# A change to a kernel

A Trainium2 kernel in Tile. Each change is traced through the code before it is run; then its result is given, and at the end why.

## The inputs

From the reference program:

~~~python
D_MODEL = 1024
BATCH = 1
SEQ = 256
DEPTH = 2
GRID_W = 64
CTX_LEN = 256
HEAD_DIM = 64
ROPE_THETA = 10000.0
A_HEADS = 6
A_KV_HEADS = 2
B_CH = 256
CONV_W = 31
C_HEADS = 6
C_KV_HEADS = 2
WINDOW = 128
BLOCK = 128
A_Q = A_HEADS * HEAD_DIM
A_KV = A_KV_HEADS * HEAD_DIM
C_Q = C_HEADS * HEAD_DIM
C_KV = C_KV_HEADS * HEAD_DIM
D_MIX = A_Q + B_CH + C_Q
D_IN = A_Q + 2 * A_KV + 2 * B_CH + C_Q + 2 * C_KV
N_GROUPS = 4
EXPERTS_PER_GROUP = 8
N_EXPERTS = N_GROUPS * EXPERTS_PER_GROUP
TOP_K = 2
D_EXPERT = 512
MOE_CHUNK = 256
N_MOD = 6
EPS = 1e-6
ATTN_SCALE = HEAD_DIM ** -0.5
kernel_name = "hymba_diffusion_hybrid_hmoe"
_drawn_inputs = setup_inputs
def setup_inputs(seed: int = 0) -> dict:
    key = jax.random.key(seed)
    ks = jax.random.split(key, 32)
    f32 = jnp.float32
    def nrm(k, shape, scale):
        return jax.random.normal(k, shape, f32) * scale
    D = D_MODEL
    return {
        "x": nrm(ks[0], (BATCH, SEQ, D), 1.0),
        "c": nrm(ks[1], (BATCH, D), 1.0),
        "ctx": nrm(ks[2], (BATCH, CTX_LEN, D), 1.0),
        "c_ctx": nrm(ks[3], (D,), 1.0),
        "norm1_g": 1.0 + nrm(ks[4], (DEPTH, D), 0.05),
        "norm2_g": 1.0 + nrm(ks[5], (DEPTH, D), 0.05),
        "w_mod": nrm(ks[6], (DEPTH, D, N_MOD * D), 0.5 * D ** -0.5),
        "b_mod": nrm(ks[7], (DEPTH, N_MOD * D), 0.02),
        "w_in": nrm(ks[8], (DEPTH, D, D_IN), D ** -0.5),
        "q_norm_g": 1.0 + nrm(ks[9], (DEPTH, HEAD_DIM), 0.05),
        "k_norm_g": 1.0 + nrm(ks[10], (DEPTH, HEAD_DIM), 0.05),
        "conv_w": nrm(ks[11], (DEPTH, CONV_W, 1, B_CH), CONV_W ** -0.5),
        "conv_b": nrm(ks[12], (DEPTH, B_CH), 0.02),
        "conv_ln_g": 1.0 + nrm(ks[13], (DEPTH, B_CH), 0.05),
        "conv_ln_b": nrm(ks[14], (DEPTH, B_CH), 0.02),
        "sink": nrm(ks[15], (DEPTH, C_HEADS), 0.5),
        "w_out": nrm(ks[16], (DEPTH, D_MIX, D), D_MIX ** -0.5),
        "w_group": nrm(ks[17], (DEPTH, D, N_GROUPS), D ** -0.5),
        "b_group": nrm(ks[18], (DEPTH, N_GROUPS), 0.01),
        "w_expert": nrm(ks[19], (DEPTH, D, N_EXPERTS), D ** -0.5),
        "b_expert": nrm(ks[20], (DEPTH, N_EXPERTS), 0.01),
        "w_gate": nrm(ks[21], (DEPTH, N_EXPERTS, D, D_EXPERT), D ** -0.5),
        "w_up": nrm(ks[22], (DEPTH, N_EXPERTS, D, D_EXPERT), D ** -0.5),
        "w_down": nrm(ks[23], (DEPTH, N_EXPERTS, D_EXPERT, D), D_EXPERT ** -0.5),
        "final_g": 1.0 + nrm(ks[24], (D,), 0.05),
    }
def setup_inputs(seed=0):
    import zlib
    import numpy as np
    out = dict(_drawn_inputs(seed))
    spreads = {}
    factors = {'norm1_g': 4.501,
     'q_norm_g': 8.0,
     'k_norm_g': 8.0,
     'conv_b': 7.155,
     'conv_ln_g': 4.529,
     'conv_ln_b': 8.0,
     'sink': 8.0,
     'b_group': 5.672,
     'b_expert': 5.447}
    for name, (base, spread) in spreads.items():
        noise = np.random.default_rng([zlib.crc32(name.encode()), seed]).standard_normal(out[name].shape)
        drawn = base * np.exp(spread * noise) if base else spread * noise
        out[name] = __import__('jax').numpy.asarray(drawn.astype(out[name].dtype))
    for name, factor in factors.items():
        out[name] = (out[name] * factor).astype(out[name].dtype)
    return out
~~~

## The kernel

This version passes the check below. Parts that the changes do not touch are left out, as marked.

~~~python
from contextlib import ExitStack
import numpy as np
import concourse.bass as bass
import concourse.tile as tile
from concourse import mybir
from concourse.bass import ds
from concourse._compat import with_exitstack
F32 = mybir.dt.float32
F32R = mybir.dt.float32r
BF = mybir.dt.bfloat16
I32 = mybir.dt.int32
AF = mybir.ActivationFunctionType
# ... lines 13 to 16 left out
D = 1024
KC = D // 128
# ... lines 19 to 30 left out
def trunk(ctx: ExitStack, tc: tile.TileContext, t_in, rope, out, cfg):
    nc = tc.nc
    pe, ve, sc, gp, sp = nc.tensor, nc.vector, nc.scalar, nc.gpsimd, nc.sync
    (x_d, c_d, ctx_d, cctx_d, n1_d, n2_d, wmod_d, bmod_d, win_d, qg_d, kg_d, cw_d, cb_d, lg_d, lb_d,
     sink_d, wout_d, wgrp_d, bgrp_d, wexp_d, bexp_d, wgate_d, wup_d, wdown_d, fg_d) = t_in
    ring = ctx.enter_context(tc.tile_pool(name="ring", bufs=1))
    per = ctx.enter_context(tc.tile_pool(name="per", bufs=1))
    sm = ctx.enter_context(tc.tile_pool(name="sm", bufs=2))
    rt = ctx.enter_context(tc.tile_pool(name="rt", bufs=1))
    k4 = ctx.enter_context(tc.tile_pool(name="k4", bufs=cfg["k4"]))
    k2 = {t: ctx.enter_context(tc.tile_pool(name="k2" + t, bufs=n)) for t, n in cfg["k2"].items() if t != "a"}
    ps2 = ctx.enter_context(tc.tile_pool(name="ps2", bufs=2, space=PSUM))
    ps1 = ctx.enter_context(tc.tile_pool(name="ps1", bufs=4, space=PSUM))
# ... lines 44 to 46 left out
    def K2(name, shape=(128, 512), dt=F32, tag="t"):
        t = k2[tag].tile([shape[0], 256 if tag == "m" else 512], dt, tag="k2" + tag, name=name)
        n = int(np.prod(shape[1:]))
        t = t[:, :n]
        if len(shape) == 3:
            t = t.rearrange("p (a b) -> p a b", a=shape[1])
        elif len(shape) == 4:
            t = t.rearrange("p (a b c) -> p a b c", a=shape[1], b=shape[2])
        return t
# ... lines 56 to 58 left out
        return ps1.tile([128, 512], dt, tag="p1", name=name)
    turn = [0]
    def slot(name):
        turn[0] += 1
        return ring.tile([128, 2048], F32, tag=f"ring{turn[0] % cfg['ring']}", name=name)
# ... lines 64 to 78 left out
    def load_rows_two(srcs, name):
        vs = [slot(name).rearrange("p (k f) -> p k f", f=512) for _ in srcs]
# ... lines 81 to 84 left out
    def load_two(srcs, name):
        vs = [slot(name).rearrange("p (k f) -> p k f", f=512) for _ in srcs]
# ... lines 87 to 147 left out
    for i in range(4):
# ... lines 149 to 151 left out
        xtok.append(t)
# ... lines 153 to 176 left out
    def sqrt_table(after):
        sc.activation(sm.tile([128, 1], F32, name="warm"), after[:, 0:1], AF.Sqrt, scale=0.0)
    csil = K2("csil", (16, 128))
    sc.activation(csil, vec0, AF.Silu)
    sqrt_table(ident)
    pv = P1("pv0")
    pe.transpose(pv[:, 0:16], csil, ident[:16, :16])
    scT = per.tile([128, KC, 32], F32, name="scT")
# ... lines 185 to 190 left out
    xT = per.tile([128, KC, 512], F32, name="xT")
    ssq0 = per.tile([128, 4], F32, name="ssq0")
    for i in range(4):
        scr = K4("sqs")
        sc.activation(scr, xtok[i], AF.Square, accum_out=ssq0[:, i:i + 1])
        pt = P2("xt")
        for k in range(KC):
# ... lines 198 to 213 left out
    mod = [per.tile([128, 6, KC, 2], F32, name=f"mod{l}") for l in range(DEPTH)]
    amod = [per.tile([128, 2, KC, 2], F32, name=f"amod{l}") for l in range(DEPTH)]
    pick = ident.rearrange("p (q r) -> p q r", r=32)[:, :, 0:2]
    def mod_load(l, m, c0, nc, load=load_k):
        f = 128 * nc
        nr = (1024 if load is load_k4 else 2048) // f * 128
        ws = [load(wmod_d[l][nr * a:nr * a + nr, 1024 * m + 128 * c0:1024 * m + 128 * c0 + f], "wm") for a in range(D // nr)]
        b = max(nc // 4, 1)
        n, nq = 128 * b, nc // b
        def compute(two=False, eng=gp, between=None, p=None):
# ... lines 224 to 226 left out
            for k in range(KC * nq // 4):
                for q in range(4):
                    kq = k + q // nq * 4
                    c = q % nq * n
                    pe.matmul(p[0][32 * q:32 * q + 32], scT[:, kq, :], ws[128 * kq // nr][:, kq % (nr // 128), c:c + n],
                              start=k == 0, stop=k == KC * nq // 4 - 1)
# ... lines 233 to 257 left out
    def fill(two=False):
        if todo:
            f = mod_load(*todo.pop(0), 0, 8)
            with tc.high_priority(offset=-cfg["fpri"]):
                f(two)
    def finish_mods(l, m):
        while todo and todo[0] <= (l, m):
            fill()
# ... lines 266 to 280 left out
    def modulate(l, r):
# ... lines 282 to 287 left out
        def mul(k):
            if k % 2 == 0:
                hs.append(K4("hT", (128, 2, 512), F32R))
                ls.append(K4("hL", (128, 2, 512), F32R))
# ... lines 292 to 300 left out
        def shift(k):
            t = ts.pop(k)
# ... lines 303 to 314 left out
    class Splits:
        def __init__(self, w, n, chunks=range(KC), ahead=2, tag="w"):
            self.w, self.n, self.todo, self.made, self.tag = w, n, list(chunks), [], tag
            for _ in range(ahead):
                self.more()
        def more(self):
            if self.todo:
                self.made.append(split_w(self.w(self.todo.pop(0)), self.n, "w", self.tag))
        def next(self):
            self.more()
            return self.made.pop(0)
    def cfg_eng(key):
        pool = cfg.get(key, "v")
# ... lines 328 to 367 left out
    def layer(l):
        last = l == DEPTH - 1
        NT = 2 if last else 4
        N = 128 * NT
# ... lines 372 to 376 left out
        wr = rt.tile([128, KC, 64], F32, name="wr")
# ... lines 378 to 384 left out
        def load_kv(j):
            if j % 2 == 0:
                wkv.append(slot("wkv").rearrange("p (k f) -> p k f", f=512))
# ... lines 388 to 391 left out
        def load_u(j):
            wu.append(load_k4(w[256 * j:256 * j + 256, 640:1152], "wU"))
        first = []
        if l > 0:
            early = mod_load(*todo.pop(0), 0, 8)
# ... lines 397 to 406 left out
        k2["a"] = conv_pools.enter_context(tc.tile_pool(name=f"k2a{l}", bufs=cfg["k2"]["a"]))
# ... lines 408 to 411 left out
        def gate(m, pa, pb):
            sg = K2("sg")
            sc.activation(sg[:, :N], pb, AF.Sigmoid)
            ve.tensor_tensor(gpad[:, m, :NS, PAD:PAD + SEQ], pa.rearrange("p (s t) -> p s t", t=SEQ),
                             sg[:, :N].rearrange("p (s t) -> p s t", t=SEQ), op=OP.mult)
# ... lines 417 to 424 left out
        def product_u(pu, k, parts):
            for b in range(2):
                for n, (ww, hh) in enumerate(passes(k, *parts)):
                    pe.matmul(pu[:, b], ww[:, 128 * b:128 * b + 128], hh(k, 0, N), start=k == 0 and n == 0,
                              stop=k == KC - 1 and n == 2)
        if l > 0:
            h_mul(0)
            h_scale(0)
            ws = Splits(wKV, 512)
            trans.close()
            with tc.high_priority(offset=-cfg["fpri"]):
# ... lines 436 to 438 left out
        pk = [P1("pkv") for _ in range(4)]
        muls = list(range(l, KC))
        def mul_to(k):
            while muls and muls[0] <= k:
                h_mul(muls.pop(0))
        cf = cfg["fill"][l]
        cv = cfg["cv"][l]
        def product_kv(k, wh, wl, tiles=range(4)):
            for i in tiles:
                for n, (ww, hh) in enumerate(passes(k, wh, wl)):
                    pe.matmul(pk[i], hh(k, 128 * i, 128), ww, start=k == 0 and n == 0, stop=k == KC - 1 and n == 2)
            if l > 0 and k in cf[0]:
                fill(True)
        order = ExitStack()
        if l == 0:
# ... lines 454 to 473 left out
            for k in range(0, KC, 2):
# ... lines 475 to 477 left out
                if k + 2 < KC:
# ... lines 479 to 487 left out
        else:
            for k in range(KC):
                if k + 1 < KC:
# ... lines 491 to 493 left out
                product_kv(k, *ws.next())
# ... lines 495 to 501 left out
        for i in range(4):
# ... lines 503 to 506 left out
            kns.append(kn)
        todo_steps = []
        ca = K4("ca", (128, 2, 512))
        def tap(m, t):
            a = ca[:, m, :N].rearrange("p (s t) -> p s t", t=SEQ)
# ... lines 512 to 522 left out
        def between(k):
            n = phase[0]
            with tc.manual_schedule(engines={ET.DVE}):
                for _ in range(cfg["st"][l][n][k]):
                    if todo_steps:
                        todo_steps.pop(0)()
                conv(cv[n][k])
            if k in cf[1 + n]:
                fill(n == 2)
        def project_q(g):
            if g == 0:
                t2 = [P2("pq") for _ in range(NS)]
# ... lines 535 to 538 left out
            ws = Splits(wQ, 384)
            for k in range(KC):
                wh, wl = ws.next()
                for i in range(NT):
                    for n, (ww, hh) in enumerate(passes(k, wh, wl)):
                        pe.matmul(pq[i], hh(k, 128 * i, 128), ww, start=k == 0 and n == 0, stop=k == KC - 1 and n == 2)
                between(k)
            return pq
        kH = [K4("kH", (128, 2, 512), F32R) for _ in range(2)]
        kL = [K4("kL", (128, 2, 512), F32R) for _ in range(2)]
# ... lines 549 to 572 left out
        dsts = [[K4("qT", (128, 2, 512), F32R) for _ in range(3)] for _ in range(2)]
# ... lines 574 to 597 left out
        def gated_unit():
            if l == 0:
                pu = P2("pu")
                parts = [split_u(k, 1) for k in range(2)]
                for k in range(KC):
                    if k + 2 < KC:
                        parts.append(split_u(k + 2, 1))
# ... lines 605 to 608 left out
            ws = Splits(load_1024(w[:, 640:1152], "wU"), 512)
            pu = P2("pu")
            pu = [pu[:, o // 2, N * (o % 2):N * (o % 2) + N] for o in range(4)]
            for k in range(KC):
                wh, wl = ws.next()
                for o in range(4):
                    for n, (ww, hh) in enumerate(passes(k, wh, wl)):
                        pe.matmul(pu[o], ww[:, 128 * o:128 * o + 128], hh(k, 0, N), start=k == 0 and n == 0 and o % 2 == 0,
                                  stop=k == KC - 1 and n == 2 and o % 2 == 1)
# ... lines 618 to 620 left out
        def first_queries():
            pqs.append(project_q(0))
            for i in range(NT):
                qn = K2("qn", (128, 6, 64))
                sc.copy(qn, heads_of(pqs[0][i]))
                q0.append(qn)
            todo_steps.extend([query_rstd] + [lambda i=i: query_tile(0, i, phase[0] == 2) for i in range(NT)])
        todo_steps += [key_rstd] + [lambda i=i: key_tile(i, phase[0] == 2) for i in range(4)]
        for f in (gated_unit, first_queries) if cfg["u1"][l] else (first_queries, gated_unit):
            f()
            phase[0] += 1
        pqs.append(project_q(1))
# ... lines 633 to 635 left out
        def conv_norm():
            p = P1("cm")
            for m in range(2):
                pe.matmul(p[:, :N], onesc, ca[:, m, :N], start=m == 0, stop=m == 1)
            sq2 = K2("csq")
            for m in range(2):
                ve.tensor_tensor(ca[:, m, :N], ca[:, m, :N], p[:, :N], op=OP.subtract)
            q = K2("csq1")
            sc.activation(sq2[:, :N], ca[:, 0, :N], AF.Square)
            sc.activation(q[:, :N], ca[:, 1, :N], AF.Square)
            ve.tensor_tensor(sq2[:, :N], sq2[:, :N], q[:, :N], op=OP.add)
            sums.append(sq2)
            r = rstd(sum_squares(NT, "css"), NT, 256, f"cn{NT}")
            pr = P1("cr")
            row_bcast(pr, r, NT)
            for m in range(2):
                ve.tensor_tensor(ca[:, m, :N], ca[:, m, :N], pr[:, :N], op=OP.mult)
                y = K2("cy")
                sc.activation(y[:, :N], ca[:, m, :N], AF.Silu, bias=vb[:, 8 + 2 * l + m:9 + 2 * l + m],
                              scale=vb[:, 4 + 2 * l + m:5 + 2 * l + m])
                sc.copy(cH[:, m, :N], y[:, :N])
                ve.tensor_tensor(cL[:, m, :N], y[:, :N], cH[:, m, :N].bitcast(F32), op=OP.subtract)
            sqrt_table(y)
# ... lines 659 to 725 left out
        for g in range(2):
            for j in range(3):
                for i in range(2 if last else 3):
                    unit(g, j, i)
                    if later:
                        later.pop(0)()
                    n += 1
                    if n in cf[4]:
                        fill()
        conv_norm()
        conv_pools.close()
        def mixed(c):
            if c in (3, 4):
                return cH[:, c - 3, :N], cL[:, c - 3, :N]
            g, j = c // 5, c % 5
            return qT[g](j, 0, N), qT[g](3 + j, 0, N)
        def chunked(a):
            return a.rearrange("t (a p k) -> t a k p", a=2, k=4)
        def bcast_row(m, s, name, of=lambda a: a):
            t = K4(name)
            p = P2(name)
            for k in range(KC):
# ... lines 748 to 752 left out
        def router_bias():
            p = P1("pcb")
            for k in range(KC):
                pe.matmul(p[0:2, :64], mod[l][:, 3, k, :], wr[:, k, :], start=k == 0, stop=k == KC - 1)
# ... lines 757 to 768 left out
        def load_wo(oh):
            t = [slot("wo").rearrange("p (c f) -> p c f", f=512) for _ in range(2)]
# ... lines 771 to 788 left out
        def residual(o, po):
# ... lines 790 to 792 left out
            q = sq_[o] = square(o, N)
            if 0 < o < KC - 2:
                gp.tensor_tensor(sq_[0][:, :N], sq_[0][:, :N], q[:, :N], op=OP.add)
            if o % 2 == 0:
                uT.append(K4("uT", (128, 2, 512)))
# ... lines 798 to 800 left out
        def logits(k):
            for hf in range(2):
                pe.matmul(pl[64 * hf:64 * hf + 64, :nn], wrA[hf % NS][:, k, :], xT[:, k, nn * hf:nn * hf + nn],
                          start=k == 0, stop=k == KC - 1)
# ... lines 805 to 807 left out
        def gate_up(m, a, e, pr):
            return (wgate_d, wup_d)[m][l, 2 * pr + e][512 * a:512 * a + 512].rearrange("(p k) f -> p k f", k=4)
        def down(a, e, pr):
            return wdown_d[l, 2 * pr + e][256 * a:256 * a + 256].rearrange("(k p) d -> p k d", p=128)
        def down_half(h, e, pr):
            return wdown_d[l, 2 * pr + e][:, 512 * h:512 * h + 512].rearrange("(k p) d -> p k d", p=128)
        keys = [(p, m, a, e) for p in range(2) for m in range(3) for a in range(2) for e in range(2)]
        def weights_of(pr, m, a, e):
            return down(a, e, pr) if m == 2 else gate_up(m, a, e, pr)
        def preload():
            key = keys.pop(0)
            pre[key] = load_rows(weights_of(*key), "wp")
        def preload_k4():
            key = keys.pop(0)
# ... lines 822 to 824 left out
            for b in range(2):
                v = K4("wp", (128, n, src.shape[2]))
                sp.dma_start(v, src[:, n * b:n * b + n])
                t.append(v)
            pre[key] = t
        if cfg["xs"]:
            key = keys.pop(cfg["xk"])
# ... lines 832 to 835 left out
        late_mod = mod_load(*todo.pop(0), 0, 8) if todo else None
        for _ in range(cfg["ring"]):
            preload()
        def first_half(cs):
            for c in cs:
                w = split_w(wo[0](c), 512, "w")
                for o in range(4):
                    product(pp2[o // 2][:, o % 2, :N], o, c, w)
        first_half(order[:6])
        cb = router_bias()
        po_ = [P1("pwo") for _ in range(4)]
        for i in range(cfg["wo1"]):
            w = split_w(wo[1](order[i]), 512, "w")
            for o in range(4):
                product(po_[o][:, :N], o, order[i], w)
        first_half(order[6:])
        late = {}
        for c in order[cfg["wo1"]:]:
# ... lines 854 to 860 left out
        for s in range(NS):
            t = K2("wrA", (128, KC, 64))
            gp.tensor_tensor(t, wr, amod[l][:, 1, :, s, None].to_broadcast([128, KC, 64]), op=OP.mult)
            wrA.append(t)
        Brow = []
        for c in order[cfg["wo1"]:4]:
            for o in range(4):
                product(po_[o][:, :N], o, c, late[c])
        for i in range(4):
            residual(i, pp2[i // 2][:, i % 2])
        Brow.append(bcast_row(3, 0, "Brow", chunked))
        pl = P2("pl")[:, 0]
        for o in range(4):
# ... lines 874 to 876 left out
            for i in range(4):
                product(po_[o][:, :N], o, order[4 + i], late[order[4 + i]])
            if o == 0 and NS > 1:
                Brow.append(bcast_row(3, 1, "Brow", chunked))
# ... lines 881 to 895 left out
        hH = [K4("hH", (128, 1024), F32R) for _ in range(NT)]
        hL = [K4("hL", (128, 1024), F32R) for _ in range(NT)]
        def tokens(t):
            p = P2("ht")
            for k in range(KC):
# ... lines 901 to 908 left out
            (ve if t in cfg["hv"] else gp).tensor_tensor(hL[t], h, hH[t].bitcast(F32), op=OP.subtract)
# ... lines 910 to 914 left out
        for _ in range(2):
# ... lines 916 to 920 left out
        tmp = [K2("rt", (128, 4, 4, 32)) for _ in range(2)]
# ... lines 922 to 933 left out
        def own_rows():
            for t in range(2):
                xo.append(K4("xo"))
                p = P2("xot")
                for k in range(KC):
# ... lines 939 to 964 left out
        for _ in range(cfg["pre"][l] - 2):
            preload_k4()
        if last:
            for i in range(cfg["prex"]):
                key = keys.pop(0)
# ... lines 970 to 984 left out
        def keep_warm(n):
            if n:
                p = P1("warm")
                for _ in range(n):
                    pe.matmul(p, identr, hH[0][:, 0:512], start=True, stop=True)
        keep_warm(cfg["kw"][l][0])
# ... lines 991 to 998 left out
        keep_warm(cfg["kw"][l][1])
        def expert_weights():
# ... lines 1001 to 1018 left out
            ve.tensor_tensor(wt, wt, s2, op=OP.add)
            whl = rt.tile([128, 4, 32, 2], F32R, name="whl")[:, :NT]
            ve.tensor_copy(whl[:, :, :, 0], wt)
            ve.tensor_tensor(whl[:, :, :, 1], wt, whl[:, :, :, 0].bitcast(F32), op=OP.subtract)
            cnt = rt.tile([32, 1], F32, name="cnt")
            ve.tensor_copy(cnt, pp[:32, 128:129])
            ppt = P1("ppt")
            for t in range(NT):
                pe.transpose(ppt[:32, 128 * t:128 * t + 128], pos[:, t, :], ident)
            posT = K2("posT", (32, 512), F32R)
            sc.copy(posT[:, :N], ppt[:32, :N])
            return wt, whl, cnt, posT
        def row_adders(YH, YL, oht, new=P1):
            def d_major(o):
                pc = new("pc")
                pe.matmul(pc, YH[:, 128 * o:128 * o + 128], oht, start=True, stop=False)
                pe.matmul(pc, YL[:, 128 * o:128 * o + 128], oht, start=False, stop=True)
                for s in range(2):
                    sl = slice(256 * s, 256 * s + 256)
                    ve.scalar_tensor_tensor(xT[:, o, sl], pc[:, sl], mod[l][:, 5, o, s:s + 1], xT[:, o, sl],
                                            op0=OP.mult, op1=OP.add)
            def t_major(t, hf):
                pc = new("pc")
                o_, sl = oht[:, 128 * t:128 * t + 128], slice(512 * hf, 512 * hf + 512)
                pe.matmul(pc, o_, YH[:, sl], start=True, stop=False)
                pe.matmul(pc, o_, YL[:, sl], start=False, stop=True)
                ve.tensor_tensor(xo[t][:, sl], xo[t][:, sl], pc, op=OP.add)
            if last:
                return [lambda t=t, hf=hf: t_major(t, hf) for hf in range(2) for t in range(2)]
            return [lambda o=o: d_major(o) for o in range(KC)]
        def y_tiles():
            return K4("YH", (128, 1024), F32R), K4("YL", (128, 1024), F32R), K4("Yg") if last else None
        def split_y(py, h, rows, tiles):
            YH, YL, y = tiles
            sl = slice(512 * h, 512 * h + 512)
            py = py[:rows]
            if last:
                ve.tensor_tensor(y[:rows, sl], py, g2r[:rows, sl], op=OP.mult)
                py = y[:rows, sl]
            sc.copy(YH[:rows, sl], py)
            ve.tensor_tensor(YL[:rows, sl], py, YH[:rows, sl].bitcast(F32), op=OP.subtract)
        def quad(qd):
            OH = K4("OH", (128, 4, 4, 64), F32R)
            xg = [K4("xg", (128, KC, 128)) for e in range(2)]
            ws = sm.tile([128, 2], F32, name="ws")
            cur = {}
            def onehot():
                n = NT // 2 if qd == 0 else NT
                for t in range(0, NT, n):
                    ve.tensor_tensor(OH[:, t:t + n], pos[:, t:t + n, 4 * qd:4 * qd + 4, None].to_broadcast([128, n, 4, 64]),
                                     i64[:, None, None, :].to_broadcast([128, n, 4, 64]), op=OP.is_equal)
            def gather(k):
                if k % 2 == 0:
                    cur["p"] = P1("pg")
                p = cur["p"]
                dst = p[:, 256 * (k % 2):256 * (k % 2) + 256]
                for t in range(NT):
                    rhs = OH[:, t].rearrange("p e s -> p (e s)")
                    pe.matmul(dst, hH[t][:, 128 * k:128 * k + 128], rhs, start=t == 0, stop=False)
                    pe.matmul(dst, hL[t][:, 128 * k:128 * k + 128], rhs, start=False, stop=t == NT - 1)
                if k % 2:
                    v = p.rearrange("p (b e s) -> p b e s", b=2, e=2)
                    for e in range(2):
                        sc.copy(xg[e][:, k - 1:k + 1, :], v[:, :, e])
            def weights():
                pw = P1("pw")
                for e in range(2):
                    for t in range(NT):
                        pe.matmul(pw[:, 4 * e:4 * e + 4], OH[:, t, 2 * e:2 * e + 2].rearrange("p e s -> p (e s)"),
                                  whl[:, t, 4 * qd + 2 * e:4 * qd + 2 * e + 2].rearrange("p e s -> p (e s)"),
                                  start=t == 0, stop=t == NT - 1)
                w8 = sm.tile([128, 2, 2, 2], F32, name="w8")
                for e in range(2):
                    ve.tensor_tensor(w8[:, e], pw[:, 4 * e:4 * e + 4].rearrange("p (a b) -> p a b", b=2),
                                     half[:, :, None].to_broadcast([128, 2, 2]), op=OP.mult)
                ve.tensor_reduce(ws, w8.rearrange("p e a b -> p e (a b)"), axis=AX.X, op=OP.add)
            return (xg, ws), [onehot, weights] + [lambda k=k: gather(k) for k in range(KC)]
        def weight(m, a, e, pr):
            t = pre.pop((pr, m, a, e), None) or load_rows(weights_of(pr, m, a, e), "we")
            if not isinstance(t, list):
# ... lines 1099 to 1105 stand in the diff
                    w_ = (load_rows_two([weights_of(pr, m, a, e) for e in range(2)], "we") if final else
                          [weight(m, a, e, pr) for e in range(2)])
                    for k in range(4 * a, 4 * a + 4):
# ... lines 1109 to 1132 stand in the diff
                pb = P1("pb")
                se = sm.tile([32, 2, 64], F32R, name="se")
                gp.tensor_copy(se, ident[:32, 2 * pr:2 * pr + 2, None].to_broadcast([32, 2, 64]))
                pe.matmul(pb[:, :N], se.rearrange("p a b -> p (a b)"), posT[:, :N], start=True, stop=True)
                ve.tensor_scalar(oht[:, :N], pb[:, :N], slotid, None, op0=OP.is_equal)
            def products(py, wd, fs):
                for f in fs:
# ... lines 1140 to 1147 stand in the diff
                    py = P2("py")[:, 0]
                    wd = load_rows_two([down_half(h, e, pr) for e in range(2)], "we")
                    products(py, wd, range(2))
                    if h == 1:
                        finish(0, tiles, oht[:, :N], py)
                    products(py, wd, range(2, 4))
                    if h == 0 or not last:
                        split_y(py, h, 128, tiles)
                finish(1, tiles, oht[:, :N], py)
                return []
            py = P2("py")
            for a in range(2):
                wd = [weight(2, a, e, pr) for e in range(2)]
                for f in range(2 * a, 2 * a + 2):
                    for h in range(2):
# ... lines 1163 to 1169 stand in the diff
        def overflow():
            nbl = rt.tile([32, 1], F32, name="nbl")
            full = rt.tile([32, 8], F32, name="full")
            ve.tensor_tensor(full, cnt.to_broadcast([32, 8]), thr, op=OP.is_gt)
            ve.tensor_reduce(nbl, full, axis=AX.X, op=OP.add)
            pe_ = P1("pends")
            pe.matmul(pe_[:, :32], nbl.to_broadcast([32, 128]), upto, start=True, stop=True)
            ends = rt.tile([128, 32], F32, name="ends")
            ve.tensor_copy(ends, pe_[:, :32])
            before = K2("before").rearrange("p (b e) -> p b e", e=32)
            eb = ends[:, None, :].to_broadcast([128, 16, 32])
            ve.tensor_tensor(before, eb, i16[:, :, None].to_broadcast([128, 16, 32]), op=OP.is_le)
            tab = rt.tile([128, 17], F32, name="tab")
            ve.tensor_reduce(tab[:, :16], before, axis=AX.X, op=OP.add)
            ve.tensor_copy(tab[:, 16:17], ends[:, 31:32])
            ve.tensor_tensor(before, before, eb, op=OP.mult)
            off = rt.tile([128, 16], F32, name="off")
            ve.tensor_reduce(off, before, axis=AX.X, op=OP.max)
            ve.tensor_tensor(off, i16, off, op=OP.subtract)
            ve.tensor_scalar(off, off, 1.0, float(CAP), op0=OP.add, op1=OP.mult)
            tabi = rt.tile([128, 17], I32, name="tabi")
            ve.tensor_scalar(tabi, tab, 31.0, None, op0=OP.min)
            return tabi, off
        def overflow_blocks(tabi, off):
            nblk = nc.values_load(tabi[0:1, 16:17], min_val=0, max_val=16)
            sb = {n: K2(n, s, d, "w" if s == (128, 512) else "t") for n, s, d in (
                ("bOH", (128, 4, 64), F32R), ("boht", (64, 512), F32R), ("bx", (128, KC, 64), F32),
                ("bsil", (128, 512), F32), ("bact", (128, 512), F32), ("bactT", (128, 512), F32))}
            sb["y"] = y_tiles()
            sb["w"] = [K4("bw", (128, 2, 512)) for _ in range(2)]
            sb["p"] = [P1("bp") for _ in range(2)]
            sb["p2"] = P2("bp2")
            with tc.If(nblk > 0):
                with tc.For_i(0, nblk, 1) as i:
                    e = nc.values_load(tabi[0:1, ds(i, 1)], min_val=0, max_val=NE - 1)
                    block(i, e, off, sb)
        def block(i, e, off, sb):
            pc = rt.tile([128, 4], F32, name="bpos")[:, :NT]
            ve.tensor_copy(pc[:, :, None], pos[:, :, ds(e, 1)])
            oc = rt.tile([128, 1], F32, name="boff")
            ve.tensor_copy(oc, off[:, ds(i, 1)])
            ve.tensor_scalar(pc, pc, oc, None, op0=OP.subtract)
            wc = rt.tile([128, 4], F32, name="bw")[:, :NT]
            ve.tensor_copy(wc[:, :, None], wt[:, :, ds(e, 1)])
            OHx = sb["bOH"]
            ve.tensor_tensor(OHx[:, :NT], pc[:, :, None].to_broadcast([128, NT, 64]),
                             i64[:, None, :].to_broadcast([128, NT, 64]), op=OP.is_equal)
            OHf = OHx.bitcast(F32)
            p = sb["p"][0]
            for k in range(KC):
                for t in range(NT):
                    dst = p[:, 64 * k:64 * k + 64]
                    pe.matmul(dst, hH[t][:, 128 * k:128 * k + 128], OHx[:, t], start=t == 0, stop=False)
                    pe.matmul(dst, hL[t][:, 128 * k:128 * k + 128], OHx[:, t], start=False, stop=t == NT - 1)
            xg = sb["bx"]
            ve.tensor_copy(xg.rearrange("p k s -> p (k s)"), p)
            p = sb["p"][1]
            for t in range(NT):
                pe.transpose(p[:64, 128 * t:128 * t + 128], OHf[:, t], ident)
            oht = sb["boht"]
            sc.copy(oht[:, :N], p[:64, :N])
            p = sb["p"][0]
            for t in range(NT):
                pe.matmul(p[:64, 0:1], OHf[:, t], wc[:, t:t + 1], start=t == 0, stop=t == NT - 1)
            ws = rt.tile([64, 1], F32, name="bws")
            ve.tensor_copy(ws, p[:64, 0:1])
            p = sb["p2"]
            for m, src in enumerate((wgate_d, wup_d)):
                for k2_ in range(4):
                    w_ = sb["w"][k2_ % 2]
                    rows = src[l, ds(e, 1), 512 * (k2_ // 2):512 * (k2_ // 2) + 512, :].rearrange("o (p k) f -> p (o k) f", k=4)
                    gp.dma_start(w_, rows[:, 2 * (k2_ % 2):2 * (k2_ % 2) + 2])
                    for b in range(2):
                        k = 2 * k2_ + b
                        pe.matmul(p[:64, m, :], xg[:, k, :], w_[:, b, :], start=k == 0, stop=k == KC - 1)
            sil, act, actT = sb["bsil"], sb["bact"], sb["bactT"]
            sc.activation(sil[:64], p[:64, 0], AF.Silu)
            ve.scalar_tensor_tensor(act[:64], p[:64, 1], ws, sil[:64], op0=OP.mult, op1=OP.mult)
            pt = sb["p"][1]
            for f in range(4):
                pe.transpose(pt[:, 64 * f:64 * f + 64], act[:64, 128 * f:128 * f + 128], ident[:64, :64])
            sc.copy(actT[:, :256], pt[:, :256])
            for f in range(4):
                w_ = sb["w"][f % 2]
                gp.dma_start(w_, wdown_d[l, ds(e, 1), 128 * f:128 * f + 128, :].rearrange("o p (h d) -> p (o h) d", h=2))
                for h in range(2):
                    pe.matmul(p[:64, h, :], actT[:, 64 * f:64 * f + 64], w_[:, h, :], start=f == 0, stop=f == 3)
            for h in range(2):
                split_y(p[:, h], h, 64, sb["y"])
            YH, YL = sb["y"][:2]
            turn = [0]
            def new(name):
                turn[0] ^= 1
# ... lines 1263 to 1277 stand in the diff
                adders = row_adders(YH, YL, oht)
                for o in range(4 * h, 4 * h + 4):
                    adders[o]()
                    q = sq_[o] = square(o, N)
                    if o in (1, 2, 3):
                        gp.tensor_tensor(sq_[0], sq_[0], q, op=OP.add)
                if h == 1:
                    p = P1("ss1")
                    for i, o in enumerate((0, 4, 5, 6, 7)):
                        sum_tokens(p, sq_[o], NT, i == 0, i == 4)
                    ss1.append(p[:, :NT])
                return
            if h == 0:
                adders = row_adders(YH, YL, oht)
                for t in range(2):
                    adders[t]()
                    sc.activation(scr[t][:, 0:512], xo[t][:, 0:512], AF.Square, accum_out=ssf[:, t, 0:1])
                    gp.tensor_tensor(xo[t][:, 0:512], xo[t][:, 0:512], fg[:, 0:512], op=OP.mult)
                return
            for q in range(2):
                sl = slice(512 + 256 * q, 768 + 256 * q)
                ve.tensor_tensor(Yg[:, sl], py[:, 256 * q:256 * q + 256], g2r[:, sl], op=OP.mult)
            for q in range(2):
                sl = slice(512 + 256 * q, 768 + 256 * q)
                for t in range(2):
                    pc = P1("pc")
                    pe.matmul(pc[:, :256], oht[:, 128 * t:128 * t + 128].bitcast(F32), Yg[:, sl], start=True, stop=True)
                    ve.tensor_tensor(xo[t][:, sl], xo[t][:, sl], pc[:, :256], op=OP.add)
                    sc.activation(scr[t][:, sl], xo[t][:, sl], AF.Square, accum_out=ssf[:, t, q + 1:q + 2])
            ss = sm.tile([128, 2], F32, name="ssfin")
            ve.tensor_reduce(ss, ssf, axis=AX.X, op=OP.add)
            r = rstd(ss, 2, D, "fin")
            for t in range(2):
                sl = slice(512, 1024)
                ve.scalar_tensor_tensor(scr[t][:, sl], xo[t][:, sl], r[:, t:t + 1], fg[:, sl], op0=OP.mult, op1=OP.mult)
# ... lines 1313 to 1321 stand in the diff
            nxt, steps = quad(qd + 1) if qd < 7 and (qd or cfg["n0"]) else (None, [])
            for e in range(2):
                if qd == 0 and e == 1 and not cfg["n0"]:
                    nxt, steps = quad(1)
# ... lines 1326 to 1345 stand in the diff
            if qd == 5:
                for f in adders:
                    f()
                adders = []
                overflow_blocks(*table[0])
    for l in range(DEPTH):
        layer(l)
_INS = ["x", "c", "ctx", "c_ctx", "norm1_g", "norm2_g", "w_mod", "b_mod", "w_in", "q_norm_g", "k_norm_g", "conv_w",
        "conv_b", "conv_ln_g", "conv_ln_b", "sink", "w_out", "w_group", "b_group", "w_expert", "b_expert", "w_gate",
        "w_up", "w_down", "final_g"]
_CFG = {"g0": 6, "hv": (3,), "fpri": 1000, "kw": ((12, 6), (6, 4)), "prex": 2, "ff": (3, 2), "n0": 0, "wo1": 2,
        "pre": (3, 4), "ring": 8, "k4": 18, "k2": {"w": 6, "t": 7, "m": 1, "a": 2}, "tls": 1, "ha": (), "xs": 1,
        "xk": 23, "u1": (1, 0),
        "cv": (((0, 0, 0, 0, 0, 0, 0, 0), (2, 2, 2, 2, 2, 2, 2, 2), (2, 2, 2, 2, 2, 2, 2, 2)), ((0, 0, 0, 0, 0, 0, 0, 0), (0, 0, 0, 0, 0, 0, 0, 0), (4, 4, 4, 4, 4, 4, 4, 4))),
        "st": (((0, 0, 0, 0, 1, 0, 0, 0), (1, 0, 1, 0, 1, 0, 1, 0), (0, 2, 0, 1, 1, 1, 1, 0)), ((0, 1, 0, 1, 0, 0, 1, 0), (0, 1, 2, 0, 1, 1, 1, 0), (0, 0, 0, 0, 0, 0, 0, 0))),
        "fill": (((), (7,), (2,), (2, 6), (2,)), ((), (0,), (2, 7), (2,), ())), "wl": "vvvvvg"}
def _rope_table():
    n_freq = HD // 4
    t = np.arange(SEQ)
    inv = (10000.0 ** (-np.arange(n_freq, dtype=np.float32) / n_freq)).astype(np.float32)
    ang = np.stack([(t // 64).astype(np.float32)[:, None] * inv, (t % 64).astype(np.float32)[:, None] * inv], 1)
    cos, sin = np.cos(ang), np.sin(ang)
    tab = np.stack([np.stack([cos, cos], 2), np.stack([-sin, sin], 2)], 0).reshape(2, 2, 128, 64)
    return np.ascontiguousarray(tab.transpose(2, 0, 1, 3)).astype(np.float32)
def build(shapes, cfg=None):
    import concourse.bacc as bacc
    nc = bacc.Bacc("TRN2", target_bir_lowering=False, num_devices=1)
    t_in = [nc.dram_tensor(f"in_{n}_dram", shapes[n], F32, kind="ExternalInput").ap() for n in _INS]
    rope = nc.dram_tensor("in_rope_dram", (128, 2, 2, 64), F32, kind="ExternalInput").ap()
    out = nc.dram_tensor("out_0_dram", (1, SEQ, D), F32, kind="ExternalOutput").ap()
    with tile.TileContext(nc, schedule_with_timeline_sim=bool((cfg or _CFG).get("tls"))) as tc:
        trunk(tc, t_in, rope, out, cfg or _CFG)
    return nc
def kernel(**inputs):
    from concourse.bass_utils import run_bass_kernel_spmd
    arrays = {f"in_{n}_dram": np.ascontiguousarray(inputs[n]) for n in _INS}
    nc = build({n: arrays[f"in_{n}_dram"].shape for n in _INS})
    arrays["in_rope_dram"] = _rope_table()
    r = run_bass_kernel_spmd(nc, [arrays], core_ids=[0])
    return r.results[0]["out_0_dram"]
~~~

## The check

Each version is built for the chip and then run in the instruction-level simulator with its race detector on. The run must end, and the outputs must be finite and agree with the reference within bounds. A version can fail by a data race, a semaphore race, a deadlock, NaN or inf, wrong values, a read of memory that it has not written, or a refusal by the build. The simulator fills memory that was never written with NaN and refuses most reads of bytes that still belong to an earlier tile. Tile gives a tile its slot at its first write; tiles of one tag take their slots in the order in which the code first writes them, while other ready work may be reordered; a deadlock over slots is found when the kernel is built.

## Change 1, to the kernel above

~~~diff
--- before.py
+++ after.py
@@ -1099,7 +1099,7 @@
                 return lambda k: t[:, k]
             n = 1 if m == 2 else 2
             return lambda k: t[k // n][:, k % n]
-        def pair(pr, xg, ws, fill, final, finish):
+        def pair(pr, xg, ws, burst, final, finish):
             p = P2("pgu")
             for m in range(2):
                 for a in range(2):
@@ -1109,24 +1109,21 @@
                         for e in range(2):
                             pe.matmul(p[64 * e:64 * e + 64, m, :], xg[:, k, 64 * e:64 * e + 64], w_[e](k % 4),
                                       start=k == 0, stop=k == KC - 1)
-                        if k % 2:
-                            if not final or m == 0:
-                                fill()
-            sil = K2("sil", tag="w")
-            sc.activation(sil, p[:, 0], AF.Silu)
-            if final:
-                sqrt_table(sil)
+                if m == 0:
+                    sil = K2("sil", tag="w")
+                    sc.activation(sil, p[:, 0], AF.Silu)
+                    if final:
+                        sqrt_table(sil)
+                    burst(0)
             act = K2("act", tag="w")
             ve.scalar_tensor_tensor(act, p[:, 1], ws, sil, op0=OP.mult, op1=OP.mult)
-            for _ in range(cfg["ff"][0] if final else 2):
-                fill()
+            burst(1)
             pt = P1("pat")
             for f in range(4):
                 pe.transpose(pt[:, 128 * f:128 * f + 128], act[:, 128 * f:128 * f + 128], ident)
             actT = K2("actT", tag="w")
             sc.copy(actT, pt)
-            for _ in range(cfg["ff"][1] if final else 1):
-                fill()
+            burst(2)
             tiles = y_tiles()
             oht = K2("oht", (128, 512), F32R)
             def slots():
@@ -1140,8 +1137,6 @@
                     for e in range(2):
                         pe.matmul(py[64 * e:64 * e + 64, :], actT[:, 128 * f + 64 * e:128 * f + 64 * e + 64],
                                   wd[e](f), start=f == 0, stop=f == 3)
-                    if f % 2:
-                        fill()
             if final:
                 slots()
                 for h in range(2):
@@ -1163,7 +1158,8 @@
                         for e in range(2):
                             pe.matmul(py[64 * e:64 * e + 64, h], actT[:, 128 * f + 64 * e:128 * f + 64 * e + 64],
                                       wd[e](f % 2)[:, 512 * h:512 * h + 512], start=f == 0, stop=f == 3)
-                    fill()
+                if a == 0:
+                    burst(3)
             for h in range(2):
                 split_y(py[:, h], h, 128, tiles)
             return [slots] + row_adders(tiles[0], tiles[1], oht[:, :N])
@@ -1263,15 +1259,13 @@
                 return sb["p"][turn[0]]
             for f in row_adders(YH[:64], YL[:64], oht[:, :N], new):
                 f()
-        (cur, steps), queue, table = quad(0), [], []
+        (cur, steps), table = quad(0), []
         onehot, weights = steps[:2]
         gathers = steps[2:]
-        ng = cfg["g0"]
-        for f in [onehot] + gathers[:ng]:
+        for f in [onehot] + gathers:
             f()
         wt, whl, cnt, posT = expert_weights()
         rorder.close()
-        queue += [lambda a=a: [f() for f in gathers[a:a + 2]] for a in range(ng, KC, 2)] + [weights]
         def finish(h, tiles, oht, py):
             YH, YL, Yg = tiles
             if not last:
@@ -1313,9 +1307,6 @@
                 sc.activation(scr[t][:, 0:512], xo[t][:, 0:512], AF.Identity, scale=r[:, t:t + 1])
                 for sl in (slice(0, 512), slice(512, 1024)):
                     sp.dma_start(out[0, 128 * t:128 * t + 128, sl], scr[t][:, sl])
-        def step():
-            if queue:
-                queue.pop(0)()
         man = lambda: tc.manual_schedule(engines={ET.PE, ET.DVE, ET.Activation})
         adders = []
         for qd in range(8):
@@ -1326,20 +1317,22 @@
                 if not last and qd == 7 and e == 1:
                     trans.enter_context(tc.manual_schedule(engines={ET.PE, ET.DVE, ET.Activation, ET.Pool}))
                 with man():
-                    n = len(steps) // 2 if qd else cfg["n0"]
+                    n = 6 if qd else 0
                     mine, steps = (steps[:n], steps[n:]) if e == 0 else (steps, [])
+                    at = [adders[:4] or [weights], mine[:6], adders[4:6], adders[6:]]
+                    at[3] += mine[6:]
                     if qd == 0 and e == 1:
-                        mine = mine + [lambda: table.append(overflow())]
-                    queue += adders[:5] + mine[:2] + adders[5:7] + mine[2:4] + adders[7:] + mine[4:]
+                        at[2].append(lambda: table.append(overflow()))
+                    def burst(i):
+                        for f in at[i]:
+                            f()
                     final = qd == 7 and e == 1
                     if final and last:
                         fg = K4("fg")
                         bcast_load(fg, fg_d, D)
                         scr = [K4("fs") for _ in range(2)]
                         ssf = sm.tile([128, 2, 3], F32, name="ssf")
-                    adders = pair(2 * qd + e, cur[0][e], cur[1][:, e:e + 1], step, final, finish)
-                    while queue:
-                        step()
+                    adders = pair(2 * qd + e, cur[0][e], cur[1][:, e:e + 1], burst, final, finish)
             cur = nxt
             if qd == 1:
                 extra.close()
~~~

### Trace

1. The diff, hunk by hunk.
 - `pair` takes `burst` in place of `fill`. No buffer changes.
 - The per-`k` `fill()` goes. `sil` (K2 tag "w") and its Silu move to the end of `m == 0`, followed by `burst(0)`, before the `m == 1` matmuls into `p[:, 1]`.
 - `burst(1)` follows `act`, and `burst(2)` follows `actT`.
 - `products` (the final path) loses its `fill()`.
 - The non-final down loop gets `burst(3)` after `a == 0`.
 - The prologue runs all eight gathers of quad 0. The queue is gone, and quad 0's `weights` is no longer queued.
 - `step` is removed.
 - The driver builds `at`, four lists from `adders`, `mine` and `[weights]`. The closing `while queue: step()` is removed.

2. Moved `sil`. Does it read `p[:, 0]` complete?
 - For `m == 0` the matmuls stop at `k == KC - 1`, which is a = 1, k = 7.
 - Silu is written after the a loop, at the indentation of `if m == 0:` inside `for m`.
 - `p` is `P2("pgu")` and `py` takes `[:, 0]` as 512 columns of such a tile, so `p[:, 0]` is one bank of 512 fp32 and `p[:, 1]` the next.
 - Silu reads one bank while TensorE writes the other. Tile orders same-bank pairs. The reader and writer have a complete group, so this closes.

3. `P1` tiles opened inside a burst.
 - `gather(k)` opens `pg` at even k and copies it out at odd k.
 - With e = 0 and qd from 1 to 6, `mine` is `[onehot, weights, g0..g3]`, so `burst(1)` ends on an odd gather.
 - With e = 1 and qd from 1 to 6, `mine` is `[g4..g7]`, which also ends on an odd gather.
 - For qd = 0, e = 1, `mine` holds all ten steps: six go to `at[1]` and g4..g7 to `at[3]`. No `pg` is left half open across another list. Closed by `mine[:6]` and `n = 6`.

4. Quad 0 weights at the first pair.
 - At qd = 0, e = 0, `adders` is `[]`, so `adders[:4] or [weights]` yields `[weights]`. It runs in `burst(0)`, before `act` reads `ws`.
 - `whl` comes from `expert_weights()`, called earlier. `ws` of quad 0 is therefore written before `ve.scalar_tensor_tensor(act, p[:, 1], ws, sil, ...)`. This trip is right.

5. Does `or [weights]` fire at any other trip?
 - `adders` after a non-final pair has `[slots]` plus 8 (layer 0) or 4 (last layer) entries, so it is not empty for most trips.
 - At the end of qd = 5 the code runs `for f in adders: f()` and then `adders = []`.
 - At qd = 6, e = 0, `adders[:4]` is empty again, so `at[0]` is `[weights]`.
 - The name `weights` was bound once per layer, by `onehot, weights = steps[:2]` from `quad(0)`. It is never rebound.
 - So quad 0's closure runs a second time, six quads late. It reads quad 0's `OH` and writes quad 0's `ws` again through `ve.tensor_reduce(ws, ...)`.

6. What does the late access do to slots?
 - `ws = sm.tile([128, 2], F32, name="ws")` is in `sm`, `bufs=2`. Each `quad` makes one.
 - A tile's release depends on all its accessors, so ws0 keeps its slot from qd = 0 until the write at qd = 6.
 - ws1 is first written by quad 1's `weights` in qd = 0, e = 1, `burst(1)`. It takes the second slot. Both are now held.
 - ws2 is first written at qd = 1, e = 0, `burst(1)` of pair 2, because `mine[1]` is quad 2's `weights`. It needs a slot.
 - ws0's release is behind qd = 6. ws1 is still to be read by `act` of pair 3 (`cur[1][:, 1:2]`), so only that read can free a slot.

7. Can pair 3's `act` run before ws2's `tensor_reduce`?
 - Both are on VectorE, and each pair stands under `man()`, which fixes the order of PE, DVE and Activation.
 - Suppose the order binds only within one block. In pair 2's block, the reduce into ws2 stands before `split_y`, whose DVE subtract writes `YL`.
 - Pair 3's `burst(0)` runs pair 2's `slots`, d0, d1, d2. `d_major` multiplies `YL` and then adds on DVE, before pair 3's `act` in pair 3's block.
 - The cycle is: ws2 reduce waits for ws1's release; that waits for `act` of pair 3; that stands behind d0's add; that needs `YL` of pair 2; that stands behind the ws2 reduce. Nothing breaks it.
 - In the earlier code quad 0's `weights` was queued once, so ws0 was free after pair 1 and ws2 could take its slot.

8. `OH` of quad 0 also stays live to qd = 6, which takes one of the 18 K4 slots. Whether that alone would stall the pool cannot be formed from the printed lines, and step 7 does not need it.

9. The final pair. Is every list of `at` run?
 - In `pair`, `burst(0)`, `burst(1)` and `burst(2)` precede `if final:`. That branch ends in `return []`, and `burst(3)` stands only in the later non-final loop.
 - At qd = 7, e = 1 in layer 0, `adders` has nine entries: slots, d0..d7. `at[0]` is slots, d0..d2; `at[2]` is d3, d4; `at[3]` is d5, d6, d7.
 - Those three never run. Pair 14's contribution to features 640..1023 of `xT` is lost in layer 0, and the drain that once caught leftovers is removed.
 - In the last layer `adders` has five entries, so `adders[6:]` is empty and nothing is lost there.
 - This would give finite, wrong values if the kernel were built and ran.

10. Remaining places.
 - `overflow()` appended to `at[2]` runs at qd = 0, e = 1, before `table[0]` is read at qd = 5. `cnt` and `posT` exist by then. This closes.
 - Running gathers 6 and 7 of quad 0 before `expert_weights()` reads only `hH`, `hL` and `OH`, written earlier by program order. `xg` is written whole by k = 7 before pair 0. This closes.
 - `sqrt_table(sil)` in the final pair now stands after the Silu of `m == 0`. No other Silu follows in that pair, so it closes.

11. Weighing.
 - Two faults stand: the repeated quad 0 `weights` at qd = 6, which pins ws0 and closes a slot cycle at qd = 1, and the three lost adders of layer 0's final pair.
 - The slot cycle lies in the first layer and is found when the kernel is built, so it precedes any numerical comparison. It rests on a tile being released after all its accessors and on the printed order of DVE. The forecast is a deadlock over the `ws` slots; wrong values come second.

Verdict before the run: it deadlocks (chance of passing: 2 in 100).

### Result

The version deadlocked.

~~~text
DeadlockException: Deadlock detected!
Tile se_4443 (needed by I-4444, InstTensorCopy from kernel.py::1132) is waiting for a slot of tag 'se' (without tag= or offset=, a tile's tag is its name) of pool 'sm' (bufs=2); all of that tag's slots are held by se_4068, se_4251.
Tile ws_3845 (needed by I-3934, InstTensorReduce from kernel.py::1094) is waiting for a slot of tag 'ws' (without tag= or offset=, a tile's tag is its name) of pool 'sm' (bufs=2); all of that tag's slots are held by ws_3394, ws_3593.
Tile pc_4016 (needed by I-4017, InstMatmult from kernel.py::1034) is waiting for a slot of tag 'p1' of pool 'ps1' (bufs=4); all of that tag's slots are held by pc_3980, pc_3985, pc_4006, pc_4011.
Tile we_4099 (needed by I-4100, InstDMACopy from kernel.py::77) is waiting for a slot of tag 'ring5' of pool 'ring' (bufs=1); all of that tag's slots are held by we_4021.
If the tiles on a line above must be live at the same time, raise bufs= for their tag or give some of them another tag.
  line 1375, in kernel: nc = build({n: arrays[f"in_{n}_dram"].shape for n in _INS})
  line 1369, in build: with tile.TileContext(nc, schedule_with_timeline_sim=bool((cfg or _CFG).get("tls"))) as tc:
~~~

## Trying a fix

Steps 5 to 7 found it: the message's ws_3845 waits behind ws_3394 and ws_3593, quads 0 and 1. The `se`, `p1` and `ring5` waits are consistent with work held up behind it. The patch also cures step 9's skipped `at[3]`.

~~~diff
--- before.py
+++ after.py
@@ -1139,4 +1139,5 @@
                                   wd[e](f), start=f == 0, stop=f == 3)
             if final:
+                burst(3)
                 slots()
                 for h in range(2):
@@ -1320,5 +1321,5 @@
                     n = 6 if qd else 0
                     mine, steps = (steps[:n], steps[n:]) if e == 0 else (steps, [])
-                    at = [adders[:4] or [weights], mine[:6], adders[4:6], adders[6:]]
+                    at = [adders[:4] if qd or e else [weights], mine[:6], adders[4:6], adders[6:]]
                     at[3] += mine[6:]
                     if qd == 0 and e == 1:
~~~

Quad 0's `weights` now runs only at `qd = 0`, `e = 0`, so the first `ws` slot is free after pair 1. The added `burst(3)` adds d5, d6 and d7 before `finish(1, ...)` squares those features; the last layer's list is empty. It opens short-lived `pc` tiles after `pt` was copied out, so four P1 slots should do. The remaining risk is a slot wait that the first deadlock hid, likely in K4. Chance of passing: 84 in 100.

The patched version passed the check.

The run confirms that the two hunks together pass, not on a chip, which was not tried. It does not show what either hunk does alone, since no run had one without the other. By the code, the `at` hunk removes the slot cycle and the `burst(3)` hunk runs the skipped adders; the four bursts stay. The K4 wait that the forecast feared, a guess, did not appear. `cfg["g0"]` and `cfg["ff"]` have no printed reader left.

## Why change 1 failed

A slot of tag `ws` in pool `sm` is freed only after the last access to its tile, and there are two such slots. A use of quad 0's tile written six quads later therefore keeps one slot busy for all the trips between. The rule is that a tile's release depends on all its accessors; the message shows both slots held while a third tile waits.

Before the change, `queue += ... + [weights]` stood once per layer, so an empty `adders` could not bring the closure back.

The second fault has its own rule: a list of deferred work must be run on every path. Earlier, `while queue: step()` ran whatever the final path had left.

On a chip. The build stops while the instructions are being ordered, so no program exists and nothing reaches a chip.

The trace in hindsight. The forecast was right. Steps 5 to 7 decided it, and they hold. Step 7 leaned on a reading of how far `man()` orders DVE; the message's wait on `ws` fits it but does not prove it. Step 8's doubt stays open but was not needed: no tile of pool `k4` is among the printed waits. The patched version does not settle it, since it no longer reads quad 0's `OH` at qd = 6. Step 9's second fault was never run, since the build stopped first; it rests on the code alone. The patched version does not have it, because its final path calls `burst(3)` before `slots()`.

To carry over. When a queue is replaced by lists with an `or` fallback, find every trip on which the left side is empty, and check whether the fallback's extra run keeps an early tile of a small pool alive. Then check that each path, early returns included, runs every list.
